# A change to a kernel

A Trainium2 kernel in Tile. Each change is traced through the code before it is run; then its result is given, and at the end why.

## The inputs

From the reference program:

~~~python
D_MODEL = 1024
BATCH = 1
SEQ = 512
DEPTH = 1
GRID_W = 64
N_META = 16
NA_HEADS = 8
NA_HEAD_DIM = 64
NA_WIN_ROWS = 8
NA_WIN_COLS = 16
DIFF_HEADS = 4
DIFF_HEAD_DIM = 64
NA_WIDTH = NA_HEADS * NA_HEAD_DIM
DIFF_WIDTH = DIFF_HEADS * 2 * DIFF_HEAD_DIM
N_BRANCH = 2
IN_SPLITS = (NA_WIDTH, NA_WIDTH, NA_WIDTH, DIFF_WIDTH, DIFF_WIDTH, DIFF_WIDTH, D_MODEL, D_MODEL)
IN_COLS = sum(IN_SPLITS)
D_FF = -(-(8 * D_MODEL) // (3 * 256)) * 256
Q_BLOCK = 128
ROPE_THETA = 10000.0
NORM_EPS = 1e-6
SUBLN_EPS = 1e-5
kernel_name = "hybrid_natten_diffattn_gated_block"
_drawn_inputs = setup_inputs
def setup_inputs(seed: int = 0) -> dict:
    key = jax.random.key(seed)
    ks = jax.random.split(key, 20)
    f32 = jnp.float32
    def nrm(k, shape, scale):
        return jax.random.normal(k, shape, f32) * scale
    return {
        "x": nrm(ks[0], (BATCH, SEQ, D_MODEL), 1.0),
        "meta_tokens": nrm(ks[1], (N_META, D_MODEL), 1.0),
        "mix_norm": 1.0 + nrm(ks[2], (DEPTH, D_MODEL), 0.02),
        "w_in": nrm(ks[3], (DEPTH, D_MODEL, IN_COLS), D_MODEL ** -0.5),
        "na_rpb": nrm(ks[4], (DEPTH, NA_HEADS, 2 * NA_WIN_ROWS - 1, 2 * NA_WIN_COLS - 1), 0.1),
        "lambda_q1": nrm(ks[5], (DEPTH, DIFF_HEAD_DIM), 0.1),
        "lambda_k1": nrm(ks[6], (DEPTH, DIFF_HEAD_DIM), 0.1),
        "lambda_q2": nrm(ks[7], (DEPTH, DIFF_HEAD_DIM), 0.1),
        "lambda_k2": nrm(ks[8], (DEPTH, DIFF_HEAD_DIM), 0.1),
        "diff_subln": 1.0 + nrm(ks[9], (DEPTH, 2 * DIFF_HEAD_DIM), 0.02),
        "w_na_out": nrm(ks[10], (DEPTH, NA_WIDTH, D_MODEL), NA_WIDTH ** -0.5),
        "w_diff_out": nrm(ks[11], (DEPTH, DIFF_WIDTH, D_MODEL), DIFF_WIDTH ** -0.5),
        "w_o": nrm(ks[12], (DEPTH, D_MODEL, D_MODEL), D_MODEL ** -0.5),
        "ffn_norm": 1.0 + nrm(ks[13], (DEPTH, D_MODEL), 0.02),
        "w_gate": nrm(ks[14], (DEPTH, D_MODEL, D_FF), D_MODEL ** -0.5),
        "w_up": nrm(ks[15], (DEPTH, D_MODEL, D_FF), D_MODEL ** -0.5),
        "w_down": nrm(ks[16], (DEPTH, D_FF, D_MODEL), D_FF ** -0.5),
        "final_norm": 1.0 + nrm(ks[17], (D_MODEL,), 0.02),
    }
def setup_inputs(seed=0):
    import zlib
    import numpy as np
    out = dict(_drawn_inputs(seed))
    spreads = {}
    factors = {'mix_norm': 3.299,
     'na_rpb': 8.0,
     'lambda_q1': 8.0,
     'lambda_k2': 3.286,
     'diff_subln': 5.661,
     'ffn_norm': 3.968,
     'final_norm': 2.868}
    for name, (base, spread) in spreads.items():
        noise = np.random.default_rng([zlib.crc32(name.encode()), seed]).standard_normal(out[name].shape)
        drawn = base * np.exp(spread * noise) if base else spread * noise
        out[name] = __import__('jax').numpy.asarray(drawn.astype(out[name].dtype))
    for name, factor in factors.items():
        out[name] = (out[name] * factor).astype(out[name].dtype)
    return out
~~~

## The kernel

This version passes the check below. Parts that the changes do not touch are left out, as marked.

~~~python
import math
from contextlib import ExitStack
import numpy as np
import concourse.bass as bass
import concourse.tile as tile
from concourse import mybir
from concourse.masks import make_identity
F32 = mybir.dt.float32
F32R = mybir.dt.float32r
I32 = mybir.dt.int32
AF = mybir.ActivationFunctionType
ALU = mybir.AluOpType
AX = mybir.AxisListType
PSUM = bass.MemoryType.PSUM
P = 128
D = 1024
KT = D // P
T = 512
NMETA = 16
LT = T + NMETA
HALF = LT // 2
GRID_W = 64
ROWS = T // GRID_W
NCH = 4
CB = GRID_W // NCH
D_FF = 2816
NF = D_FF // P
EPS = 1e-6
SUB_EPS = 1e-5
LAM_INIT = 0.8 - 0.6 * math.exp(-0.3 * 0)
KCOL = [0, 128, 272, 400]
MCOL = 256
NA_RANGE = [(0, 272), (0, 400), (128, 528), (256, 528)]
NA_CHUNKS = [[0, 1], [0, 1, 2], [1, 2, 3], [2, 3]]
BM_OFF = [0, 272, 672, 1072]
BM_W = 1344
NEG = -1.0e30
POOL_MOD, POOL_SET = 2, ()
FILL_A = 1.4
WARM = 3
FILL_B = 1.4
class Kernel:
    def __init__(self, tc, aps):
        self.tc = tc
        self.nc = tc.nc
        self.a = aps
        self.slot = 0
        self.pend = {}
        self.credit = 0.0
# ... lines 50 to 66 left out
        self.wemit = 0
# ... lines 68 to 70 left out
    def wload(self, i, parts=1):
        src, nk = self.pieces[i]
        raw = self.wp.tile([P, 8, P], F32, name="wraw", tag="wraw", bufs=3)
        self.wraw[i] = raw
        h = nk // parts
        return [lambda k=k: self.nc.sync.dma_start(raw[:, k:k + h], src[:, k:k + h])
                for k in range(0, nk, h)]
    def wsplit(self, i, parts=1, eng=None):
        nc = self.nc
        nk = self.pieces[i][1]
        raw = self.wraw.pop(i)
        hi = self.wp.tile([P, 8, P], F32R, name="whi", tag="whi", bufs=2)
        lo = self.wp.tile([P, 8, P], F32R, name="wlo", tag="wlo", bufs=2)
        if eng is None:
            eng = nc.gpsimd if 3 <= i < 40 and i % POOL_MOD in POOL_SET else nc.vector
        h = nk // parts
        for k in range(0, nk, h):
            nc.scalar.copy(hi[:, k:k + h], raw[:, k:k + h])
            eng.tensor_tensor(out=lo[:, k:k + h], in0=raw[:, k:k + h], in1=hi[:, k:k + h].bitcast(F32),
                              op=ALU.subtract)
        self.wt[i] = (hi, lo)
    def wnext(self):
        i = self.wtake
        for j in range(i, min(i + 4, len(self.pieces))):
            if j not in self.wt and j not in self.wraw and j >= self.wemit:
                for d in self.wload(j):
                    d()
                self.wemit = j + 1
        for j in range(i, min(i + 2, len(self.pieces))):
            if j in self.wraw:
                self.wsplit(j)
        self.wtake += 1
        return self.wt.pop(i)
    def mm3(self, outs, wh, wl, rhs, start, stop):
        nc = self.nc
        n = len(outs)
        for i in range(n):
            nc.tensor.matmul(outs[i], wh, rhs[i][0], start=start, stop=False)
        for i in range(n):
            nc.tensor.matmul(outs[i], wh, rhs[i][1], start=False, stop=False)
        for i in range(n):
            nc.tensor.matmul(outs[i], wl, rhs[i][0], start=False, stop=stop)
    def pj(self, name):
        return self.pjp.tile([P, T], F32, name=name, tag="pj")
    def split(self, hi, lo, src):
        self.nc.scalar.copy(hi, src)
        self.nc.vector.tensor_sub(lo, src, hi.bitcast(F32))
    def rsqrt(self, ms, eps, by=None):
        nc = self.nc
        p, n = ms.shape[0], ms.shape[1]
        m = self.sm.tile([P, 8], F32, name="rs_m", tag="rs_m", bufs=2)[:p, :n]
        t = self.sm.tile([P, 8], F32, name="rs_t", tag="rs_t", bufs=2)[:p, :n]
        y = self.sm.tile([P, 8], I32, name="rs_y", tag="rs_y", bufs=2)[:p, :n]
        if by is None:
            nc.vector.tensor_scalar(out=m, in0=ms, scalar1=eps, scalar2=None, op0=ALU.add)
        else:
            nc.vector.scalar_tensor_tensor(out=m, in0=by, scalar=eps, in1=ms, op0=ALU.mult, op1=ALU.add)
        nc.vector.tensor_scalar(out=y, in0=m.bitcast(I32), scalar1=1, scalar2=None,
                                op0=ALU.logical_shift_right)
        nc.vector.tensor_scalar(out=y, in0=y, scalar1=-1, scalar2=0x5F3759DF, op0=ALU.mult, op1=ALU.add)
        y = y.bitcast(F32)
        for _ in range(3):
            nc.vector.scalar_tensor_tensor(out=t, in0=y, scalar=-0.5, in1=y, op0=ALU.mult, op1=ALU.mult)
            nc.vector.tensor_tensor(out=t, in0=t, in1=m, op=ALU.mult)
            nc.vector.scalar_tensor_tensor(out=y, in0=t, scalar=1.5, in1=y, op0=ALU.add, op1=ALU.mult)
        return y
    def mean_sq(self, ps, sqs, w, n, ones):
        for c in range(n):
            for i, sq in enumerate(sqs):
                self.nc.tensor.matmul(ps[:w, c:c + 1], sq[:, c * w:(c + 1) * w], ones[:, 0:1],
                                      start=i == 0, stop=i == len(sqs) - 1)
    def diag(self, dst, y, w, n):
        self.nc.vector.tensor_tensor(out=dst, in0=self.ident[:w, :w].unsqueeze(1).to_broadcast([w, n, w]),
                                     in1=y.unsqueeze(2).to_broadcast([w, n, w]), op=ALU.mult)
    def fill(self, us):
        self.credit += us
        while self.credit > 0:
            c = next(self.stream, None)
            if c is None:
                self.credit = 0.0
                return
            self.credit -= c
    def drain_until(self, cond):
        while not cond():
            self.credit -= next(self.stream)
    def setup(self):
        nc, a = self.nc, self.a
        cp, at = self.cp, self.attn
# ... lines 159 to 162 left out
        vec = cp.tile([P, 25], F32, name="vec")
        nc.gpsimd.dma_start(vec, a["vec"])
        self.g1, self.g2, self.g3 = vec[:, 0:8], vec[:, 8:16], vec[:, 16:24]
        A1 = self.A1
        self.xh = A1.tile([P, KT, LT], F32R, name="xh")
        self.xl = A1.tile([P, KT, LT], F32R, name="xl")
        xr = []
        for tag in ("ath", "atl"):
            xb = at.tile([P, 4, LT], F32, name="xr", tag=tag, bufs=1)
            xr += [xb[:, i] for i in range(4)]
        w0 = self.wload(0, 2)
        self.wemit = 1
# ... lines 175 to 179 left out
        wz = at.tile([P, T], F32, name="wz", tag="o", bufs=2)
        nc.vector.memset(wz, 0.0)
        pz = self.pj("pz")
        for _ in range(WARM):
            nc.tensor.matmul(pz, wz[:, :P], wz, start=True, stop=True)
        self.wsplit(0, 2)
        for k in range(KT):
            nc.scalar.activation(self.xh[:, k], xr[k], AF.Copy, scale=self.g1[:, k:k + 1])
            nc.vector.scalar_tensor_tensor(out=self.xl[:, k], in0=xr[k],
                                           scalar=self.g1[:, k:k + 1], in1=self.xh[:, k].bitcast(F32),
                                           op0=ALU.mult, op1=ALU.subtract)
        sa = at.tile([P, LT], F32, name="sa", tag="w", bufs=2)
        ssq = at.tile([P, LT], F32, name="ssq", tag="w", bufs=2)
        nc.gpsimd.tensor_tensor(out=sa, in0=xr[0], in1=xr[0], op=ALU.mult)
        for k in (1, 2):
            sq = at.tile([P, LT], F32, name="sq", tag="e", bufs=3)
# ... lines 196 to 198 left out
        for k in (4, 5, 6, 7):
            sq = at.tile([P, LT], F32, name="sq", tag="e", bufs=3)
            nc.scalar.activation(sq, xr[k], AF.Square)
            nc.vector.tensor_tensor(out=ssq, in0=ssq, in1=sq, op=ALU.add)
        self.ssq = (sa, ssq)
        self.ones_d = cp.tile([P, 1], F32, name="ones_d")
        nc.gpsimd.memset(self.ones_d, 1.0 / D)
        self.ones_h = cp.tile([P, 1], F32, name="ones_h")
        nc.gpsimd.memset(self.ones_h, 1.0 / P)
        self.ones = cp.tile([P, P], F32, name="ones")
        nc.gpsimd.memset(self.ones, 1.0)
        self.ident = cp.tile([P, P], F32, name="ident")
        make_identity(nc, self.ident)
        self.cos = self.attn.tile([P, LT], F32, name="cos")
        self.sin = self.attn.tile([P, LT], F32, name="sin")
        nc.gpsimd.dma_start(self.cos, a["rope"][0])
        nc.gpsimd.dma_start(self.sin, a["rope"][1])
        lv = self.sm.tile([P, 4, 64], F32, name="lv")
        nc.gpsimd.dma_start(lv, a["lam"].partition_broadcast(P))
        self.mask = at.tile([P, 3, 48], F32, name="mask")
        nc.gpsimd.dma_start(self.mask, a["mask"])
        self.aM = [at.tile([P, T], F32R, name=f"aM{i}") for i in range(2)]
        self.VM = [at.tile([P, 2, P], F32R, name=f"VM{i}") for i in range(2)]
        for t in self.aM + self.VM:
            nc.gpsimd.memset(t.bitcast(F32), 0.0)
        self.gs = cp.tile([P, 1], F32, name="gs")
        nc.gpsimd.tensor_scalar(out=self.gs, in0=vec[:, 24:25], scalar1=1.0 - LAM_INIT,
                                scalar2=None, op0=ALU.mult)
        self.lv = lv
        self.R = A1.tile([P, LT], F32, name="R")
        self.na = 0
        self.nv = 0
    def stats(self, later):
        nc = self.nc
        W = 88
        ms = self.pj("ms")
        self.mean_sq(ms, self.ssq, W, 6, self.ones_d)
        y = self.rsqrt(ms[:W, 0:6], EPS)
        yield 1.3
        dg = self.attn.tile([P, LT], F32, name="dg", tag="e", bufs=3)
        self.diag(dg[:W].rearrange("p (c q) -> p c q", c=6), y, W, 6)
        yield 2.0
        for i in range(2):
            s = slice(i * HALF, (i + 1) * HALF)
            rp = self.pj("rp")
            nc.tensor.matmul(rp[:, :HALF], self.ones[:W], dg[:W, s], start=True, stop=True)
            nc.scalar.copy(self.R[:, s], rp[:, :HALF])
            nc.vector.tensor_tensor(out=self.cos[:, s], in0=self.cos[:, s], in1=self.R[:, s], op=ALU.mult)
            nc.vector.tensor_tensor(out=self.sin[:, s], in0=self.sin[:, s], in1=self.R[:, s], op=ALU.mult)
        for fn in later:
            fn()
        lt = self.sm.tile([P, 2, 64], F32, name="lt")
        le = self.sm.tile([P, 2], F32, name="le")
        self.nlam = self.cp.tile([P, 1], F32, name="nlam")
        for i in range(2):
            nc.vector.tensor_tensor_reduce(out=lt[:, i], in0=self.lv[:, 2 * i], in1=self.lv[:, 2 * i + 1],
                                           scale=1.0, scalar=0.0, op0=ALU.mult, op1=ALU.add,
                                           accum_out=le[:, i:i + 1])
        nc.scalar.activation(le, le, AF.Exp)
        nc.vector.tensor_tensor(out=self.nlam, in0=le[:, 1:2], in1=le[:, 0:1], op=ALU.subtract)
        nc.vector.tensor_scalar(out=self.nlam, in0=self.nlam, scalar1=-LAM_INIT, scalar2=None, op0=ALU.add)
        yield 1.0
    def dense_full(self, name, outs):
        wh, wl = self.wnext()
        ps = [self.pj(name + "0"), self.pj(name + "1")]
        outs += [p[:, :HALF] for p in ps]
        for k in range(KT):
            self.mm3(outs, wh[:, k], wl[:, k],
                     [(self.xh[:, k, i * HALF:(i + 1) * HALF], self.xl[:, k, i * HALF:(i + 1) * HALF])
                      for i in range(2)], k == 0, k == KT - 1)
            if k < KT - 1:
                yield 0.7
    def dense_real(self, name, outs):
        wh, wl = self.wnext()
        ps = self.pj(name)
        outs.append(ps)
        o = v2(ps)
        for k in range(KT):
            self.mm3([o], wh[:, k], wl[:, k], [(rcols(self.xh[:, k]), rcols(self.xl[:, k]))],
                     k == 0, k == KT - 1)
            if k < KT - 1:
                yield 0.65
    def gate_block(self, dst, between=None):
        o = []
        n = 0
        for c in self.dense_real("pg", o):
            yield c
            n += 1
            if n == 4 and between is not None:
                yield from between
        self.nc.vector.tensor_tensor(out=v2(dst), in0=v2(o[0]), in1=rcols(self.R), op=ALU.mult)
        yield 0.65
    def stack_q(self, qhl, st):
        nc = self.nc
        for c in range(2):
            r = slice(64 * c, 64 * c + 64)
            qs = self.attn.tile([P, T], F32R, name="qs", tag="qs", bufs=3)
            nc.sync.dma_start(qs.bitcast(F32)[0:64], qhl.bitcast(F32)[r, 0])
            nc.sync.dma_start(qs.bitcast(F32)[64:128], qhl.bitcast(F32)[r, 1])
            st["q"].append(qs)
    def stack_k(self, khl, st):
        nc = self.nc
        for c in range(2):
            r = slice(64 * c, 64 * c + 64)
            kd = self.attn.tile([P, 2, LT], F32R, name="kd", tag="kd", bufs=3)
            nc.sync.dma_start(kd.bitcast(F32)[0:64], khl.bitcast(F32)[r])
            nc.sync.dma_start(kd.bitcast(F32)[64:128], khl.bitcast(F32)[r])
            st["k"].append(kd)
    def v_dense(self, st):
        nc = self.nc
        outs = []
        yield from self.dense_full("pv", outs)
        vt = self.stg.tile([P, LT], F32, name="vt", tag="vt", bufs=1)
        for i in range(2):
            s = slice(i * HALF, (i + 1) * HALF)
            nc.vector.tensor_tensor(out=vt[:, s], in0=outs[i], in1=self.R[:, s], op=ALU.mult)
        st["vt"] = vt
        yield 0.7
    def v_transpose(self, st, diff):
        nc = self.nc
        vt = st["vt"]
        tp = self.tp.tile([P, T], F32, name="tpv", tag="tp")
        for c in range(NCH):
            nc.tensor.transpose(tp[:, c * P:(c + 1) * P], vt[:, KCOL[c]:KCOL[c] + P], self.ident)
        vhl = self.attn.tile([P, 8, P], F32R, name="vhl", tag="vhl", bufs=2)
        vm = self.VM[self.nv % 2]
        self.nv += 1
        if diff:
            vh, vl = vhl[:, 0:4], vhl[:, 4:8]
            tv = tp.rearrange("p (c e) -> p c e", c=4)
            self.split(vh, vl, tv)
        else:
            tv = tp.rearrange("p (c e) -> p c e", c=8)
            self.split(vhl[:, :, 0:64], vhl[:, :, 64:128], tv)
        yield 0.45
        mp = self.tp.tile([P, T], F32, name="mpv", tag="tp")
        nc.tensor.transpose(mp[0:NMETA, :P], vt[:, MCOL:MCOL + NMETA], self.ident)
        if diff:
            nc.scalar.copy(vm[0:16, 0], mp[0:16, :P])
            nc.vector.tensor_sub(vm[64:80, 0], mp[0:16, :P], vm[0:16, 0].bitcast(F32))
            nc.scalar.copy(vm[32:48, 0], vm[0:16, 0].bitcast(F32))
        else:
            mv = mp[0:16, :P].rearrange("p (h e) -> p h e", h=2)
            nc.scalar.copy(vm[0:16, :, 0:64], mv)
            nc.vector.tensor_sub(vm[0:16, :, 64:128], mv, vm[0:16, :, 0:64].bitcast(F32))
            nc.scalar.copy(vm[32:48], vm[0:16].bitcast(F32))
        st["v"] = vhl
        st["vm"] = vm
        yield 0.1
    def rope(self, raw, hl, cos, sin, n):
        nc = self.nc
        sw = self.attn.tile([P, LT], F32, name="sw", tag="sw", bufs=2)
        for i in range(4):
            j = i ^ 1
            nc.sync.dma_start(sw[32 * i:32 * i + 32, :n], raw[32 * j:32 * j + 32, :n])
        shp = (lambda t: v2(t)) if n == T else (lambda t: t)
        nc.vector.tensor_tensor(out=shp(raw[:, :n]), in0=shp(raw[:, :n]), in1=cos, op=ALU.mult)
        nc.vector.tensor_tensor(out=shp(sw[:, :n]), in0=shp(sw[:, :n]), in1=sin, op=ALU.mult)
        nc.vector.tensor_tensor(out=raw[:, :n], in0=raw[:, :n], in1=sw[:, :n], op=ALU.add)
        self.split(hl[:, 0], hl[:, 1], raw[:, :n])
    def k_dense(self, u, st, diff, defer=None):
        nc = self.nc
        outs = []
        yield from self.dense_full("pk", outs)
        khl = self.stg.tile([P, 2, LT], F32R, name="khl", tag="khl", bufs=1)
        raw = self.stg.tile([P, LT], F32, name="raw", tag="raw", bufs=2)
        for i in range(2):
            s = slice(i * HALF, (i + 1) * HALF)
            if diff:
                nc.scalar.copy(raw[:, s], outs[i])
            else:
                nc.vector.tensor_tensor(out=raw[:, s], in0=outs[i], in1=self.R[:, s], op=ALU.mult)
        def rest():
            if diff:
                self.rope(raw, khl, self.cos, self.sin, LT)
            else:
                self.split(khl[:, 0], khl[:, 1], raw)
            self.stack_k(khl, st)
        if defer is None:
            rest()
        else:
            defer.append(rest)
        yield 0.7
    def q_dense(self, u, st, diff, defer=None):
        nc = self.nc
        outs = []
        yield from self.dense_real("pq", outs)
        ps = outs[0]
        qhl = self.stg.tile([P, 2, T], F32R, name="qhl", tag="qhl", bufs=1)
        raw = self.stg.tile([P, LT], F32, name="raw", tag="raw", bufs=2)[:, :T]
        if diff:
            nc.scalar.activation(raw, ps, AF.Copy, scale=0.125)
        else:
            nc.vector.scalar_tensor_tensor(out=v2(raw), in0=v2(ps), scalar=0.125, in1=rcols(self.R),
                                           op0=ALU.mult, op1=ALU.mult)
        def rest():
            if diff:
                self.rope(raw, qhl, rcols(self.cos), rcols(self.sin), T)
            else:
                self.split(qhl[:, 0], qhl[:, 1], raw)
            self.stack_q(qhl, st)
            st["ready"] = True
        if defer is None:
            rest()
        else:
            defer.append(rest)
        yield 0.65
    def at_tiles(self, st):
        st["ath"] = self.attn.tile([P, NCH, T], F32R, name="ath", tag="ath", bufs=1)
        st["atl"] = self.attn.tile([P, NCH, T], F32R, name="atl", tag="atl", bufs=1)
        st["mp"] = self.mp.tile([P, T], F32, name="mp", tag="mp")
    def meta_evac(self, mp, third):
        nc = self.nc
        am = self.aM[self.na % 2]
        self.na += 1
        nc.scalar.copy(am[0:16], mp[0:16])
        nc.vector.tensor_sub(am[32:48], mp[0:16], am[0:16].bitcast(F32))
        if third:
            nc.scalar.copy(am[64:80], am[0:16].bitcast(F32))
        return am
    def d_scores(self, h, st, s):
        nc, at = self.nc, self.attn
        b, c = s // 2, s % 2
        q = slice(b * P, (b + 1) * P)
        if s == 0:
            st["l1"] = self.sm.tile([P, 4], F32, name="l1", tag="l1", bufs=2)
        if c == 0:
            st["l"] = self.sm.tile([P, 2], F32, name="l", tag="l", bufs=4)
            st["e"] = []
        l = st["l"]
        sc = self.sp.tile([P, 2, 512], F32, name="s", tag="s")
# ... lines 430 to 434 left out
        m = self.sm.tile([P, 1], F32, name="m", tag="m", bufs=4)
        nc.vector.tensor_reduce(out=m, in_=sc[:, :, :HALF], op=ALU.max, axis=AX.XY, negate=True)
        e = at.tile([P, LT], F32, name="e", tag="e", bufs=3)
# ... lines 438 to 440 left out
        if c == 1:
            r = self.sm.tile([P, 1], F32, name="r", tag="r", bufs=4)
# ... lines 443 to 446 left out
            w = at.tile([P, LT], F32, name="w", tag="w", bufs=2)
            nc.vector.scalar_tensor_tensor(out=w, in0=e, scalar=r, in1=st["e"][0], op0=ALU.mult, op1=ALU.add)
            self.at_slot(2, lambda: self.d_transpose(h, st, b, w))
    def d_transpose(self, h, st, b, w):
# ... lines 451 to 455 left out
        tp = self.tp.tile([P, T], F32, name="tp", tag="tp")
# ... lines 457 to 463 left out
    def d_pv(self, h, st, am):
# ... lines 465 to 471 left out
        o = self.attn.tile([P, T], F32, name="o", tag="o", bufs=2)
        nc.scalar.copy(o, pv)
        sq = self.attn.tile([P, LT], F32, name="sqh", tag="e", bufs=3)
        nc.scalar.activation(sq[:, :T], o, AF.Square)
        self.at_slot(1, lambda: self.d_norm1(h, st, o, sq))
    def d_norm1(self, h, st, o, sq):
        ms = self.pj("msh")
        self.mean_sq(ms, [sq[:, :T]], P, 4, self.ones_h)
        y = self.rsqrt(ms[:, 0:4], SUB_EPS, st["l1"])
        dg = self.attn.tile([P, LT], F32, name="dg", tag="e", bufs=3)
        self.diag(dg[:, :T].rearrange("p (c q) -> p c q", c=4), y, P, 4)
        self.at_slot(1, lambda: self.d_norm2(h, o, dg))
    def d_norm2(self, h, o, dg):
        nc = self.nc
        rp = self.pj("rph")
        nc.tensor.matmul(rp, self.ones, dg[:, :T], start=True, stop=True)
        nc.vector.scalar_tensor_tensor(out=self.od[:, h], in0=o, scalar=self.gs[:, 0:1], in1=rp,
                                       op0=ALU.mult, op1=ALU.mult)
    def build_bm(self, head):
        nc, a = self.nc, self.a
        tt = self.attn.tile([P, ROWS, 48], F32, name="toep", tag="toep", bufs=1)
        nc.gpsimd.dma_start(tt, a["rpb"][head])
        bm = self.attn.tile([P, BM_W], F32, name="bm", tag="bm", bufs=2)
# ... lines 495 to 507 left out
    def n_scores(self, u, st, s):
        nc, at = self.nc, self.attn
# ... lines 510 to 514 left out
        if b % 2 == 0:
            st["sc"] = self.sp.tile([P, 2, 512], F32, name="s", tag="s")
# ... lines 517 to 519 left out
        e = at.tile([P, LT], F32, name="en", tag="e", bufs=3)
        m = self.sm.tile([P, 1], F32, name="m", tag="m", bufs=4)
        l = self.sm.tile([P, 2], F32, name="l", tag="l", bufs=4)
# ... lines 523 to 527 left out
        w = at.tile([P, LT], F32, name="w", tag="w", bufs=2)
        nc.vector.tensor_scalar(out=w[:, :n], in0=e[:, :n], scalar1=l[:, 1:2], scalar2=None, op0=ALU.mult)
        self.at_slot(2, lambda: self.n_transpose(u, st, hd, b, w))
    def n_transpose(self, u, st, hd, b, w):
# ... lines 532 to 536 left out
        tp = self.tp.tile([P, T], F32, name="tp", tag="tp")
# ... lines 538 to 548 left out
    def n_pv(self, u, st, hd, am, ath, atl):
# ... lines 550 to 558 left out
        if hd == 0:
            st["on"] = self.attn.tile([P, T], F32, name="on", tag="o", bufs=2)
        on = st["on"]
        r = slice(64 * hd, 64 * hd + 64)
        tmp = self.attn.tile([P, LT], F32, name="otmp", tag="e", bufs=3)
        nc.scalar.copy(tmp[r, :T], pv[64:128])
        nc.vector.tensor_tensor(out=on[r], in0=pv[0:64], in1=tmp[r, :T], op=ALU.add)
        if hd == 1:
            self.split(self.onh[:, u], self.onl[:, u], on)
            if u == 3:
                st["done"] = True
    def at_slot(self, d, fn):
        self.pend.setdefault(self.slot + d, []).append(fn)
    def dense_unit(self, i):
        diff = i % 2 == 0
        u = i // 2
        st = self.sts[i]
        st.update(q=[], k=[])
        yield from self.k_dense(u, st, diff)
        yield from self.q_dense(u, st, diff)
        yield from self.v_dense(st)
        yield from self.gate_block(self.gates[:, i], self.v_transpose(st, diff))
    def dense_first(self):
        st = self.sts[0]
        st.update(q=[], k=[])
        later = []
        yield from self.k_dense(0, st, True, later)
        yield from self.q_dense(0, st, True, later)
        g = self.stats(later)
        for n, c in enumerate(self.v_dense(st)):
            if n in (2, 5):
                next(g)
            if n == 6:
                next(g)
        yield from self.gate_block(self.gates[:, 0], self.v_transpose(st, True))
    def stream_a(self):
        for i in range(1, 8):
            while self.cur < i - 1:
                yield None
            yield from self.dense_unit(i)
        while self.cur < 7:
            yield None
        self.sstg.close()
        X2 = self.sM2.enter_context(self.tc.tile_pool(name="M2", bufs=1, side="right"))
        self.m2 = X2.tile([P, KT, T], F32, name="m2")
        for m in range(8):
            yield from self.gate_block(self.m2[:, m])
        yield from self.diff_out()
    def diff_out(self):
# ... lines 608 to 610 left out
        odh = self.attn.tile([P, NCH, T], F32R, name="odh", tag="ath", bufs=1)
        odl = self.attn.tile([P, NCH, T], F32R, name="odl", tag="atl", bufs=1)
# ... lines 613 to 625 left out
    def run(self):
        tc, nc, a = self.tc, self.nc, self.a
        es = ExitStack()
        self.cp = es.enter_context(tc.tile_pool(name="cp", bufs=1))
        self.sm = es.enter_context(tc.tile_pool(name="sm", bufs=1))
        self.wp = es.enter_context(tc.tile_pool(name="wp", bufs=1))
        sA2 = ExitStack()
        A2 = sA2.enter_context(tc.tile_pool(name="A2", bufs=1))
        self.od = A2.tile([P, 4, T], F32, name="od")
        self.onh = A2.tile([P, 4, T], F32R, name="onh")
        self.onl = A2.tile([P, 4, T], F32R, name="onl")
        self.gates = A2.tile([P, 8, T], F32, name="gates")
        sA1 = ExitStack()
        self.A1 = sA1.enter_context(tc.tile_pool(name="A1", bufs=1))
        sat = ExitStack()
        self.attn = sat.enter_context(tc.tile_pool(name="attn", bufs=1))
        self.sstg = ExitStack()
        self.stg = self.sstg.enter_context(tc.tile_pool(name="stg", bufs=1, side="right"))
        self.sM2 = ExitStack()
        sps = ExitStack()
        self.pjp = sps.enter_context(tc.tile_pool(name="pjp", bufs=3, space=PSUM))
        self.tp = sps.enter_context(tc.tile_pool(name="tp", bufs=2, space=PSUM))
        self.mp = sps.enter_context(tc.tile_pool(name="mp", bufs=1, space=PSUM))
        self.sp = sps.enter_context(tc.tile_pool(name="sp", bufs=1, space=PSUM))
# ... lines 650 to 654 left out
        for _ in self.dense_first():
# ... lines 656 to 679 left out
        for _ in self.stream:
# ... lines 681 to 687 left out
    def phase_b(self, sA2):
        tc, nc, a = self.tc, self.nc, self.a
        with ExitStack() as top:
            self.pjp = top.enter_context(tc.tile_pool(name="pjb", bufs=8, space=PSUM))
            X = top.enter_context(tc.tile_pool(name="X", bufs=1, side="right"))
            x1 = X.tile([P, KT, T], F32, name="x1")
            bt = top.enter_context(tc.tile_pool(name="bt", bufs=1, side="right"))
            sX = ExitStack()
            XG = sX.enter_context(tc.tile_pool(name="XG", bufs=1, side="right"))
            xgh = XG.tile([P, KT, T], F32R, name="xgh")
            xgl = XG.tile([P, KT, T], F32R, name="xgl")
# ... lines 699 to 701 left out
            M = sM.enter_context(tc.tile_pool(name="M", bufs=1))
            mh = M.tile([P, KT, T], F32R, name="mh")
            ml = M.tile([P, KT, T], F32R, name="ml")
# ... lines 705 to 719 left out
            ssq = bt.tile([P, T], F32, name="ssq2", tag="ssq", bufs=1)
            for m in range(KT):
# ... lines 722 to 725 left out
                nc.vector.tensor_tensor(out=x1[:, m], in0=x1[:, m], in1=po, op=ALU.add)
                nc.scalar.activation(xgh[:, m], x1[:, m], AF.Copy, scale=self.g2[:, m:m + 1])
                nc.vector.scalar_tensor_tensor(out=xgl[:, m], in0=x1[:, m], scalar=self.g2[:, m:m + 1],
                                               in1=xgh[:, m].bitcast(F32), op0=ALU.mult, op1=ALU.subtract)
                sq = self.sum_sq(bt, ssq, x1[:, m], m)
            sM.close()
            sA2.close()
            sG = ExitStack()
            G = sG.enter_context(tc.tile_pool(name="G", bufs=1))
            gh = G.tile([P, NF, T], F32R, name="gh")
            gl = G.tile([P, NF, T], F32R, name="gl")
            R2 = bt.tile([P, T], F32, name="R2")
            for f in range(NF):
                pgu = []
                for j in range(2):
                    wh, wl = self.wnext()
                    ps = self.pj("pf")
                    for k in range(KT):
                        self.mm3([ps], wh[:, k], wl[:, k], [(xgh[:, k], xgl[:, k])], k == 0, k == KT - 1)
                    pgu.append(ps)
                    if f == 0 and j == 0:
                        ms = self.pj("ms2")
                        self.mean_sq(ms, (ssq, sq), P, 4, self.ones_d)
                        y = self.rsqrt(ms[:, 0:4], EPS)
                        dg = bt.tile([P, T], F32, name="dg", tag="t0", bufs=3)
                        self.diag(dg.rearrange("p (c q) -> p c q", c=4), y, P, 4)
                if f == 0:
                    rp = self.pj("rp2")
                    nc.tensor.matmul(rp, self.ones, dg, start=True, stop=True)
                    nc.scalar.copy(R2, rp)
                s = bt.tile([P, T], F32, name="s", tag="t0", bufs=3)
                u = bt.tile([P, T], F32, name="u", tag="t1", bufs=2)
                nc.vector.tensor_tensor(out=s, in0=pgu[0], in1=R2, op=ALU.mult)
                nc.scalar.activation(s, s, AF.Silu)
                nc.vector.tensor_tensor(out=u, in0=pgu[1], in1=R2, op=ALU.mult)
                nc.vector.tensor_tensor(out=u, in0=s, in1=u, op=ALU.mult)
                self.split(gh[:, f], gl[:, f], u)
            sX.close()
            W2 = top.enter_context(tc.tile_pool(name="W2", bufs=1, side="right"))
            ssq = bt.tile([P, T], F32, name="ssq3", tag="ssq", bufs=1)
            for m in range(KT - 1):
                pd = self.pj("pdn")
                for k in range(NF):
                    if k % 8 == 0:
                        wh, wl = self.wnext()
                    self.mm3([pd], wh[:, k % 8], wl[:, k % 8], [(gh[:, k], gl[:, k])], k == 0, k == NF - 1)
                nc.vector.tensor_tensor(out=x1[:, m], in0=x1[:, m], in1=pd, op=ALU.add)
                self.sum_sq(bt, ssq, x1[:, m], m)
                nc.scalar.activation(x1[:, m], x1[:, m], AF.Copy, scale=self.g3[:, m:m + 1])
            wq = []
            for p in range(3):
                raw = W2.tile([P, 8, P], F32, name=f"raw{p}")
                hi = W2.tile([P, 8, P], F32R, name=f"hi{p}")
                lo = W2.tile([P, 8, P], F32R, name=f"lo{p}")
# ... lines 780 to 784 left out
            H = T // 2
            def dense(t):
                pd = self.pj("pdh")[:, :H]
                for k in range(NF):
                    wh, wl = wq[k // 8]
                    self.mm3([pd], wh[:, k % 8], wl[:, k % 8], [(gh[:, k, t], gl[:, k, t])], k == 0, k == NF - 1)
                    yield k
                nc.vector.tensor_tensor(out=x1[:, m, t], in0=x1[:, m, t], in1=pd, op=ALU.add)
            def finish(t):
                sq = bt.tile([P, T], F32, name="sq", tag="t0", bufs=3)[:, :H]
                nc.scalar.activation(sq, x1[:, m, t], AF.Square)
                nc.scalar.activation(x1[:, m, t], x1[:, m, t], AF.Copy, scale=self.g3[:, m:m + 1])
                ms = self.pj("ms3")
                self.mean_sq(ms, (sq,), P, 2, self.ones_d)
                v = self.sm.tile([P, 2], F32, name="v3", tag="v3", bufs=2)
                y = self.sm.tile([P, 2], F32, name="y3", tag="y3", bufs=2)
                u = self.sm.tile([P, 2], F32, name="u3", tag="u3", bufs=2)
                c0 = t.start // P
                nc.vector.tensor_tensor(out=v, in0=ms[:, 0:2], in1=msa[:, c0:c0 + 2], op=ALU.add)
                nc.scalar.activation(u, v, AF.Sqrt)
                nc.vector.reciprocal(y, u)
                nc.vector.scalar_tensor_tensor(out=u, in0=y, scalar=-0.5, in1=y, op0=ALU.mult, op1=ALU.mult)
                nc.vector.tensor_tensor(out=u, in0=u, in1=v, op=ALU.mult)
                nc.vector.scalar_tensor_tensor(out=y, in0=u, scalar=1.5, in1=y, op0=ALU.add, op1=ALU.mult)
                yield
                dg = bt.tile([P, T], F32, name="dg", tag="t1", bufs=2)[:, :H]
                self.diag(dg.rearrange("p (c q) -> p c q", c=2), y, P, 2)
                rp = self.pj("rp3")[:, :H]
                nc.tensor.matmul(rp, self.ones, dg, start=True, stop=True)
                rs = bt.tile([P, T], F32, name="rs", tag="t0", bufs=3)[:, :H]
                nc.scalar.copy(rs, rp)
                for c in (0, 3, 1, 2):
                    o = x1[:, 2 * c:2 * c + 2, t]
                    eng, r = (nc.gpsimd, rs) if c == 3 else (nc.vector, rp)
                    eng.tensor_tensor(out=o, in0=o, in1=r.unsqueeze(1).to_broadcast([P, 2, H]), op=ALU.mult)
                    (nc.sync, nc.scalar)[c % 2].dma_start(
                        a["out"][2 * c:2 * c + 2, :, t].rearrange("m p t -> p m t"), o)
                yield
            for k in dense(slice(0, H)):
                if k == 3:
                    ms = self.pj("msa")
                    self.mean_sq(ms, (ssq,), P, 4, self.ones_d)
                    msa = self.sm.tile([P, 4], F32, name="msa")
                    nc.vector.tensor_scalar(out=msa, in0=ms[:, 0:4], scalar1=EPS, scalar2=None, op0=ALU.add)
            fin = finish(slice(0, H))
            for k in dense(slice(H, T)):
                if k in (4, 10):
                    next(fin)
            for _ in finish(slice(H, T)):
                pass
            sG.close()
    def sum_sq(self, bt, ssq, x, m):
        nc = self.nc
        if m == 0:
            nc.scalar.activation(ssq, x, AF.Square)
            return None
        sq = bt.tile([P, T], F32, name="sq", tag="t0", bufs=3)
        nc.scalar.activation(sq, x, AF.Square)
        if m < KT - 1:
            nc.gpsimd.tensor_tensor(out=ssq, in0=ssq, in1=sq, op=ALU.add)
        return sq
def v2(t):
    return t.rearrange("p (b n) -> p b n", b=2)
def rcols(t):
    return bass.AP(t.tensor, t.offset, [list(t.ap[0]), [272, 2], [1, 256]])
_INS = ["x", "vec", "lam", "w_in", "rope", "mask", "rpb", "w_df", "w_na", "w_o", "w_gate", "w_up", "w_down"]
def _blocks(w, nb):
    k = w.shape[0] // P
    return np.ascontiguousarray(w.reshape(k, P, nb, P).transpose(2, 1, 0, 3))
def _perm():
    j, r, c = np.meshgrid(np.arange(NCH), np.arange(ROWS), np.arange(CB), indexing="ij")
    return (r * GRID_W + j * CB + c).reshape(-1)
# ... lines 857 to 874 left out
    rope = np.stack([np.cos(ang)[i], np.sin(ang)[i] * sgn]).astype(np.float32)
# ... lines 876 to 879 left out
        st = np.clip(c - 8, 0, GRID_W - 16)
# ... lines 881 to 897 left out
def kernel(**inputs):
# ... lines 899 to 903 left out
    for name in _INS:
        t = arr[name]
        arrays[f"in_{name}_dram"] = t
        aps[name] = nc.dram_tensor(f"in_{name}_dram", t.shape, mybir.dt.from_np(t.dtype),
                                   kind="ExternalInput").ap()
    aps["out"] = nc.dram_tensor("out_0_dram", (KT, P, T), F32, kind="ExternalOutput").ap()
# ... lines 910 to 917 left out
~~~

## The check

Each version is built for the chip and then run in the instruction-level simulator with its race detector on. The run must end, and the outputs must be finite and agree with the reference within bounds. A version can fail by a data race, a semaphore race, a deadlock, NaN or inf, wrong values, a read of memory that it has not written, or a refusal by the build. The simulator fills memory that was never written with NaN and refuses most reads of bytes that still belong to an earlier tile. Tile gives a tile its slot at its first write; tiles of one tag take their slots in the order in which the code first writes them, while other ready work may be reordered; a deadlock over slots is found when the kernel is built. The race detector takes semaphore waits and drains, with what follows from them, as order. Queue order serves between TensorE's matmuls and transposes, except in the row-tile case below; on another engine it does not order a compute instruction's write after an earlier compute instruction's read, whatever the distance. It also counts as data races, when nothing orders them, two engines on one PSUM bank and 32-partition quadrant, reads included; two matmuls from different row tiles of one tiling mode into one bank and quadrant; and two Pool instructions in which different Q7 cores both read or both write the same 16 partitions, the cores being counted from each operand's start partition. A wait on an engine's compute instruction covers its earlier compute instructions. Most reads of SBUF or PSUM bytes last written under another tensor's name are refused, padding included.

## Change 1, to the kernel above

~~~diff
--- before.py
+++ after.py
@@ -38,6 +38,7 @@
 POOL_MOD, POOL_SET = 2, ()
 FILL_A = 1.4
 WARM = 3
+ST_N = (0, 1, 2, 2, 2, 6)
 FILL_B = 1.4
 class Kernel:
     def __init__(self, tc, aps):
@@ -134,11 +135,11 @@
             nc.vector.tensor_tensor(out=t, in0=t, in1=m, op=ALU.mult)
             nc.vector.scalar_tensor_tensor(out=y, in0=t, scalar=1.5, in1=y, op0=ALU.add, op1=ALU.mult)
         return y
-    def mean_sq(self, ps, sqs, w, n, ones):
+    def mean_sq(self, ps, sq, w, n, ones):
         for c in range(n):
-            for i, sq in enumerate(sqs):
-                self.nc.tensor.matmul(ps[:w, c:c + 1], sq[:, c * w:(c + 1) * w], ones[:, 0:1],
-                                      start=i == 0, stop=i == len(sqs) - 1)
+            self.nc.tensor.matmul(ps[:w, c:c + 1], sq[:, c * w:(c + 1) * w], ones[:, 0:1],
+                                  start=True, stop=True)
+            yield
     def diag(self, dst, y, w, n):
         self.nc.vector.tensor_tensor(out=dst, in0=self.ident[:w, :w].unsqueeze(1).to_broadcast([w, n, w]),
                                      in1=y.unsqueeze(2).to_broadcast([w, n, w]), op=ALU.mult)
@@ -183,11 +184,20 @@
         for _ in range(WARM):
             nc.tensor.matmul(pz, wz[:, :P], wz, start=True, stop=True)
         self.wsplit(0, 2)
+        for d in self.wload(1):
+            d()
+        self.wemit = 2
+        self.cos = at.tile([P, LT], F32, name="cos")
+        self.sin = at.tile([P, LT], F32, name="sin")
         for k in range(KT):
             nc.scalar.activation(self.xh[:, k], xr[k], AF.Copy, scale=self.g1[:, k:k + 1])
-            nc.vector.scalar_tensor_tensor(out=self.xl[:, k], in0=xr[k],
-                                           scalar=self.g1[:, k:k + 1], in1=self.xh[:, k].bitcast(F32),
-                                           op0=ALU.mult, op1=ALU.subtract)
+            x = nc.vector.scalar_tensor_tensor(out=self.xl[:, k], in0=xr[k],
+                                               scalar=self.g1[:, k:k + 1], in1=self.xh[:, k].bitcast(F32),
+                                               op0=ALU.mult, op1=ALU.subtract)
+        self.last_x = getattr(x, "ins", x)
+        self.wsplit(1)
+        nc.sync.dma_start(self.cos, a["rope"][0])
+        nc.sync.dma_start(self.sin, a["rope"][1])
         sa = at.tile([P, LT], F32, name="sa", tag="w", bufs=2)
         ssq = at.tile([P, LT], F32, name="ssq", tag="w", bufs=2)
         nc.gpsimd.tensor_tensor(out=sa, in0=xr[0], in1=xr[0], op=ALU.mult)
@@ -200,7 +210,8 @@
             sq = at.tile([P, LT], F32, name="sq", tag="e", bufs=3)
             nc.scalar.activation(sq, xr[k], AF.Square)
             nc.vector.tensor_tensor(out=ssq, in0=ssq, in1=sq, op=ALU.add)
-        self.ssq = (sa, ssq)
+        nc.vector.tensor_tensor(out=ssq, in0=ssq, in1=sa, op=ALU.add)
+        self.ssq = ssq
         self.ones_d = cp.tile([P, 1], F32, name="ones_d")
         nc.gpsimd.memset(self.ones_d, 1.0 / D)
         self.ones_h = cp.tile([P, 1], F32, name="ones_h")
@@ -209,10 +220,6 @@
         nc.gpsimd.memset(self.ones, 1.0)
         self.ident = cp.tile([P, P], F32, name="ident")
         make_identity(nc, self.ident)
-        self.cos = self.attn.tile([P, LT], F32, name="cos")
-        self.sin = self.attn.tile([P, LT], F32, name="sin")
-        nc.gpsimd.dma_start(self.cos, a["rope"][0])
-        nc.gpsimd.dma_start(self.sin, a["rope"][1])
         lv = self.sm.tile([P, 4, 64], F32, name="lv")
         nc.gpsimd.dma_start(lv, a["lam"].partition_broadcast(P))
         self.mask = at.tile([P, 3, 48], F32, name="mask")
@@ -232,7 +239,9 @@
         nc = self.nc
         W = 88
         ms = self.pj("ms")
-        self.mean_sq(ms, self.ssq, W, 6, self.ones_d)
+        for c, _ in enumerate(self.mean_sq(ms, self.ssq, W, 6, self.ones_d)):
+            if c % 2 == 1:
+                yield 0.7
         y = self.rsqrt(ms[:W, 0:6], EPS)
         yield 1.3
         dg = self.attn.tile([P, LT], F32, name="dg", tag="e", bufs=3)
@@ -250,10 +259,11 @@
         lt = self.sm.tile([P, 2, 64], F32, name="lt")
         le = self.sm.tile([P, 2], F32, name="le")
         self.nlam = self.cp.tile([P, 1], F32, name="nlam")
-        for i in range(2):
-            nc.vector.tensor_tensor_reduce(out=lt[:, i], in0=self.lv[:, 2 * i], in1=self.lv[:, 2 * i + 1],
-                                           scale=1.0, scalar=0.0, op0=ALU.mult, op1=ALU.add,
-                                           accum_out=le[:, i:i + 1])
+        with self.tc.issue_after(self.last_x):
+            for i in range(2):
+                nc.vector.tensor_tensor_reduce(out=lt[:, i], in0=self.lv[:, 2 * i], in1=self.lv[:, 2 * i + 1],
+                                               scale=1.0, scalar=0.0, op0=ALU.mult, op1=ALU.add,
+                                               accum_out=le[:, i:i + 1])
         nc.scalar.activation(le, le, AF.Exp)
         nc.vector.tensor_tensor(out=self.nlam, in0=le[:, 1:2], in1=le[:, 0:1], op=ALU.subtract)
         nc.vector.tensor_scalar(out=self.nlam, in0=self.nlam, scalar1=-LAM_INIT, scalar2=None, op0=ALU.add)
@@ -476,11 +486,13 @@
         self.at_slot(1, lambda: self.d_norm1(h, st, o, sq))
     def d_norm1(self, h, st, o, sq):
         ms = self.pj("msh")
-        self.mean_sq(ms, [sq[:, :T]], P, 4, self.ones_h)
+        for _ in self.mean_sq(ms, sq, P, 4, self.ones_h):
+            self.fill(0.6)
+            self.credit -= 0.6
         y = self.rsqrt(ms[:, 0:4], SUB_EPS, st["l1"])
         dg = self.attn.tile([P, LT], F32, name="dg", tag="e", bufs=3)
         self.diag(dg[:, :T].rearrange("p (c q) -> p c q", c=4), y, P, 4)
-        self.at_slot(1, lambda: self.d_norm2(h, o, dg))
+        self.at_slot(2, lambda: self.d_norm2(h, o, dg))
     def d_norm2(self, h, o, dg):
         nc = self.nc
         rp = self.pj("rph")
@@ -582,15 +594,17 @@
         st = self.sts[0]
         st.update(q=[], k=[])
         later = []
-        yield from self.k_dense(0, st, True, later)
-        yield from self.q_dense(0, st, True, later)
+        for _ in self.k_dense(0, st, True, later):
+            pass
+        for _ in self.q_dense(0, st, True, later):
+            pass
         g = self.stats(later)
-        for n, c in enumerate(self.v_dense(st)):
-            if n in (2, 5):
+        for n, _ in enumerate(self.v_dense(st)):
+            for _ in range(ST_N.count(n)):
                 next(g)
-            if n == 6:
-                next(g)
-        yield from self.gate_block(self.gates[:, 0], self.v_transpose(st, True))
+        for _ in self.gate_block(self.gates[:, 0], self.v_transpose(st, True)):
+            pass
+        yield 0.0
     def stream_a(self):
         for i in range(1, 8):
             while self.cur < i - 1:
@@ -727,7 +741,7 @@
                 nc.scalar.activation(xgh[:, m], x1[:, m], AF.Copy, scale=self.g2[:, m:m + 1])
                 nc.vector.scalar_tensor_tensor(out=xgl[:, m], in0=x1[:, m], scalar=self.g2[:, m:m + 1],
                                                in1=xgh[:, m].bitcast(F32), op0=ALU.mult, op1=ALU.subtract)
-                sq = self.sum_sq(bt, ssq, x1[:, m], m)
+                self.sum_sq(bt, ssq, x1[:, m], m, KT)
             sM.close()
             sA2.close()
             sG = ExitStack()
@@ -735,6 +749,7 @@
             gh = G.tile([P, NF, T], F32R, name="gh")
             gl = G.tile([P, NF, T], F32R, name="gl")
             R2 = bt.tile([P, T], F32, name="R2")
+            held = []
             for f in range(NF):
                 pgu = []
                 for j in range(2):
@@ -742,24 +757,25 @@
                     ps = self.pj("pf")
                     for k in range(KT):
                         self.mm3([ps], wh[:, k], wl[:, k], [(xgh[:, k], xgl[:, k])], k == 0, k == KT - 1)
+                        if f == 0 and j == 1 and k < 4:
+                            if k == 0:
+                                ms = self.pj("ms2")
+                                msg = self.mean_sq(ms, ssq, P, 4, self.ones_d)
+                            next(msg)
                     pgu.append(ps)
-                    if f == 0 and j == 0:
-                        ms = self.pj("ms2")
-                        self.mean_sq(ms, (ssq, sq), P, 4, self.ones_d)
-                        y = self.rsqrt(ms[:, 0:4], EPS)
-                        dg = bt.tile([P, T], F32, name="dg", tag="t0", bufs=3)
-                        self.diag(dg.rearrange("p (c q) -> p c q", c=4), y, P, 4)
                 if f == 0:
+                    y = self.rsqrt(ms[:, 0:4], EPS)
+                    dg = bt.tile([P, T], F32, name="dg", tag="t0", bufs=3)
+                    self.diag(dg.rearrange("p (c q) -> p c q", c=4), y, P, 4)
+                held.append((f, pgu))
+                if f == 0:
+                    continue
+                if f == 1:
                     rp = self.pj("rp2")
                     nc.tensor.matmul(rp, self.ones, dg, start=True, stop=True)
                     nc.scalar.copy(R2, rp)
-                s = bt.tile([P, T], F32, name="s", tag="t0", bufs=3)
-                u = bt.tile([P, T], F32, name="u", tag="t1", bufs=2)
-                nc.vector.tensor_tensor(out=s, in0=pgu[0], in1=R2, op=ALU.mult)
-                nc.scalar.activation(s, s, AF.Silu)
-                nc.vector.tensor_tensor(out=u, in0=pgu[1], in1=R2, op=ALU.mult)
-                nc.vector.tensor_tensor(out=u, in0=s, in1=u, op=ALU.mult)
-                self.split(gh[:, f], gl[:, f], u)
+                while held:
+                    self.glu(bt, R2, gh, gl, *held.pop(0))
             sX.close()
             W2 = top.enter_context(tc.tile_pool(name="W2", bufs=1, side="right"))
             ssq = bt.tile([P, T], F32, name="ssq3", tag="ssq", bufs=1)
@@ -770,7 +786,7 @@
                         wh, wl = self.wnext()
                     self.mm3([pd], wh[:, k % 8], wl[:, k % 8], [(gh[:, k], gl[:, k])], k == 0, k == NF - 1)
                 nc.vector.tensor_tensor(out=x1[:, m], in0=x1[:, m], in1=pd, op=ALU.add)
-                self.sum_sq(bt, ssq, x1[:, m], m)
+                self.sum_sq(bt, ssq, x1[:, m], m, KT - 1)
                 nc.scalar.activation(x1[:, m], x1[:, m], AF.Copy, scale=self.g3[:, m:m + 1])
             wq = []
             for p in range(3):
@@ -795,7 +811,8 @@
                 nc.scalar.activation(sq, x1[:, m, t], AF.Square)
                 nc.scalar.activation(x1[:, m, t], x1[:, m, t], AF.Copy, scale=self.g3[:, m:m + 1])
                 ms = self.pj("ms3")
-                self.mean_sq(ms, (sq,), P, 2, self.ones_d)
+                for _ in self.mean_sq(ms, sq, P, 2, self.ones_d):
+                    yield
                 v = self.sm.tile([P, 2], F32, name="v3", tag="v3", bufs=2)
                 y = self.sm.tile([P, 2], F32, name="y3", tag="y3", bufs=2)
                 u = self.sm.tile([P, 2], F32, name="u3", tag="u3", bufs=2)
@@ -811,38 +828,45 @@
                 self.diag(dg.rearrange("p (c q) -> p c q", c=2), y, P, 2)
                 rp = self.pj("rp3")[:, :H]
                 nc.tensor.matmul(rp, self.ones, dg, start=True, stop=True)
-                rs = bt.tile([P, T], F32, name="rs", tag="t0", bufs=3)[:, :H]
-                nc.scalar.copy(rs, rp)
-                for c in (0, 3, 1, 2):
-                    o = x1[:, 2 * c:2 * c + 2, t]
-                    eng, r = (nc.gpsimd, rs) if c == 3 else (nc.vector, rp)
-                    eng.tensor_tensor(out=o, in0=o, in1=r.unsqueeze(1).to_broadcast([P, 2, H]), op=ALU.mult)
-                    (nc.sync, nc.scalar)[c % 2].dma_start(
-                        a["out"][2 * c:2 * c + 2, :, t].rearrange("m p t -> p m t"), o)
+                for i, (c, n) in enumerate(((0, 1), (1, 1), (2, 2), (4, 2), (6, 2))):
+                    o = x1[:, c:c + n, t]
+                    nc.vector.tensor_tensor(out=o, in0=o, in1=rp.unsqueeze(1).to_broadcast([P, n, H]), op=ALU.mult)
+                    (nc.sync, nc.scalar)[i % 2].dma_start(
+                        a["out"][c:c + n, :, t].rearrange("m p t -> p m t"), o)
                 yield
             for k in dense(slice(0, H)):
                 if k == 3:
                     ms = self.pj("msa")
-                    self.mean_sq(ms, (ssq,), P, 4, self.ones_d)
+                    msg = self.mean_sq(ms, ssq, P, 4, self.ones_d)
+                if 3 <= k < 7:
+                    next(msg)
+                if k == 7:
                     msa = self.sm.tile([P, 4], F32, name="msa")
                     nc.vector.tensor_scalar(out=msa, in0=ms[:, 0:4], scalar1=EPS, scalar2=None, op0=ALU.add)
             fin = finish(slice(0, H))
             for k in dense(slice(H, T)):
-                if k in (4, 10):
+                if k in (4, 5, 6, 13):
                     next(fin)
             for _ in finish(slice(H, T)):
                 pass
             sG.close()
-    def sum_sq(self, bt, ssq, x, m):
+    def glu(self, bt, R2, gh, gl, f, pgu):
+        nc = self.nc
+        s = bt.tile([P, T], F32, name="s", tag="t0", bufs=3)
+        u = bt.tile([P, T], F32, name="u", tag="t1", bufs=2)
+        nc.vector.tensor_tensor(out=s, in0=pgu[0], in1=R2, op=ALU.mult)
+        nc.scalar.activation(s, s, AF.Silu)
+        nc.vector.tensor_tensor(out=u, in0=pgu[1], in1=R2, op=ALU.mult)
+        nc.vector.tensor_tensor(out=u, in0=s, in1=u, op=ALU.mult)
+        self.split(gh[:, f], gl[:, f], u)
+    def sum_sq(self, bt, ssq, x, m, n):
         nc = self.nc
         if m == 0:
             nc.scalar.activation(ssq, x, AF.Square)
-            return None
-        sq = bt.tile([P, T], F32, name="sq", tag="t0", bufs=3)
-        nc.scalar.activation(sq, x, AF.Square)
-        if m < KT - 1:
-            nc.gpsimd.tensor_tensor(out=ssq, in0=ssq, in1=sq, op=ALU.add)
-        return sq
+        else:
+            sq = bt.tile([P, T], F32, name="sq", tag="t0", bufs=3)
+            nc.scalar.activation(sq, x, AF.Square)
+            (nc.gpsimd if m < n - 1 else nc.vector).tensor_tensor(out=ssq, in0=ssq, in1=sq, op=ALU.add)
 def v2(t):
     return t.rearrange("p (b n) -> p b n", b=2)
 def rcols(t):
~~~

### Trace

1. The hunks in order.
 - Constant `ST_N`.
 - `mean_sq` becomes a generator over one `sq`, one matmul per trip.
 - Setup: `wload(1)`, `wemit = 2`, `wsplit(1)`. `cos`/`sin` tiles are made earlier and loaded on sync. `last_x` is kept. `sa` is added into `ssq` on Vector.
 - `stats`: yields inside the matmul loop; `issue_after` around the lambda reductions.
 - `d_norm1`: `fill` between matmuls, raw `sq` passed; `d_norm2` moves to slot +2.
 - `dense_first`: loops swallow the yields, `ST_N` counts drive `g`, one final yield.
 - Phase B: `sum_sq` takes `n`. `ms2` is interleaved with f=0, j=1. `held` delays the `glu` of f=0 by one f. `ms3` and `msa` are spread out. The final scaling is all on Vector in five chunks; `rs` is gone.

2. Is every generator `mean_sq` driven to its end?
 - `stats` enumerates it.
 - `d_norm1` loops over it.
 - `ms2`: `next(msg)` at k=0,1,2,3 is four calls for n=4. Each call emits a matmul before yielding, so columns 0..3 are written before `rsqrt(ms[:, 0:4])`.
 - `msa`: calls at k=3,4,5,6, and the read is at k=7.
 - `finish` loops over it.
 No column is read unwritten.

3. `stats` against `ST_N`. The yields are: after c=1, c=3, c=5 (three), 1.3, 2.0, 1.0, six in all. `ST_N.count(n)` gives 1 at n=0, 1 at n=1, 3 at n=2, 1 at n=6, also six. At n=2 the calls do c=4,5; then rsqrt; then `dg`. At n=6 the call writes `R`, scales `cos`/`sin` and runs `later`. `dense_full` yields n=0..6, then k=7 is emitted and `vt` reads `self.R`. `R` is therefore emitted first, and no StopIteration arises.

4. PSUM slots in `dense_first`: `pj` has 3. `pk0`, `pk1`, `pq` fill them. `pv0`, `pv1` take the two freed by the copies into `raw`, and `ms` (first written after k=0 of pv) takes the one freed by q's activation. These evacuations go to `raw` (bufs=2), so both proceed without `later`. The two `rp` tiles then follow `ms` in the third slot, each released by its `scalar.copy`. `pv0`/`pv1` wait only for `R`. No cycle.

5. Do the `ms` starts, now placed between open pv groups, clear their bits? The Trainium skill's PSUM page says a first matmul clears the written-bits of its own 2 KiB bank on the quadrants it touches. `ms` is its own `[P, T]` F32 tile, 2048 bytes, a full bank, so the pv and pf banks keep their bits. Columns inside `ms` are single-matmul groups, and the cleared bits of earlier columns leave their data in place. Closed.

6. Weights. After `wsplit(0, 2)`, `wload(1)` sets `wraw[1]` and `wsplit(1)` moves it to `wt[1]`.
 - First `wnext`: i=0, j=0,1 are in `wt`, and 2,3 load since `wemit` is 2. raw3 reuses raw0's slot, already read by its split. Neither 0 nor 1 is split again. Piece 0 is returned.
 - Second: i=1 loads 4 and splits 2 into the hi/lo slot of piece 0, whose matmuls were emitted before.
 No piece is skipped or doubled in these calls.

7. `cos` and `sin` are written by the sync DMA in setup, and first read in the sixth `stats` step through the same tiles. `ssq` gets `sa` from Vector after the k=7 addition. `sa` comes from Pool, with cross-engine waits made by Tile. Lines 196-198 are left out, but the old code summed both halves with an accumulating pair and the new sum is the same. `ssq` columns: 6·88 = 528 = LT. Values agree.

8. `issue_after(self.last_x)`: the anchor is the k=7 Vector subtraction, traced earlier, and the block contains Vector instructions only. The edge points backward in program order, and the subtraction depends on nothing in the block. It adds order and removes no wait for `lv` or `le`; since the subtraction depends on nothing in the block, it closes no cycle.

9. `d_norm1` with `fill`. Does the stream exhaust `pj` while `msh` is open? Entering with credit c0 ≤ 0: the first fill may run one 0.7 chunk, leaving c0−0.1, then −0.6 makes c0−0.7. The next adds 0.6, is not positive, and runs nothing. So at most about one chunk runs. The stream holds at most two `pj` tiles, having emitted the evacuation of older ones first, and `msh` is the third. A None chunk sets credit to 0, then −0.6; the next fill reaches 0 and stops. `drain_until` follows the same conditions as before. The callers of the pended functions are in left-out lines of run; the printed stream body never calls them, so re-entry is not shown.

10. `d_norm2` one slot later. `dg` (tag "e", bufs 3) lives two slots. `sqh` ends at norm1. Beside `dg`, each natten slot opens one `en` that ends at its `w`. Three slots suffice. If a later `en` waits for `dg`, the matmul in `d_norm2` depends on `dg` and a `pj` slot only, not on that `en`. `o` (bufs 2) is one per unit, so `o` and `on` coexist.

11. Does `diff_out` read `od` too early? The last differential unit is i=6; unit 7 follows. `d_norm2` lands a few slots into unit 7, while the stream must first emit eight gate blocks of 5.2 each after `cur` reaches 7. `diff_out` comes after about 41.6 of credit. Run's slot loop is left out, but one extra slot is small against that. `st["l1"]` has two buffers and is read in norm1, unmoved.

12. `dense_first` now yields once; the loop body at the caller is partly left out, so nothing follows from it.

13. Phase B `held`. At f=0: `pf`×2 and `ms2`. At f=1: two more `pf`, then `rp2`. Six of eight banks. `dg` (t0, bufs 3) is the only live t0 tile then. `R2` is written at f=1 before `glu` of f=0, then f=1. At f=2 through f=21, one pop each. All 22 columns of `gh`/`gl` are written before `sX.close()`.

14. `sum_sq`: with n=8, m=1..6 on Pool and m=7 on Vector, so all eight are in `ssq`. With n=7, m=6 is on Vector, and block 7 arrives through `ms3` plus `msa`. Same sum. A Pool-then-Vector update of `ssq` is a tracked dependency, and all operands are SBUF.

15. `finish`: yields after c=0, c=1, after `y`, and at the end. `next(fin)` at k=4,5,6,13 is four calls; the fourth stores the outputs. Chunks (0,1),(1,1),(2,2),(4,2),(6,2) cover 0..7 once. `rp` is read by Vector only, as its sole PSUM operand, which is legal; Pool no longer touches this step. The second half's add goes to columns 256..511, apart from the stores of 0..255.

16. Weighing: no fault was found in the printed code. The riskiest new access is the stream work between the `msh` matmuls, closed by `self.credit -= 0.6` and the three `pj` slots. The next is `R` before `vt`, closed by the count of six. What remains is the unseen slot loop in run. The forecast is a pass.

Verdict before the run: it passes the check (chance of passing: 87 in 100).

### Result

The version passed the check.

## Why change 1 passed

A near version read memory that it had not written, or went out of bounds:

~~~text
RuntimeError: Attempt to read data for sbuf tensor R_195 (id: 43) accessed memory that's uninitialized
~~~

From that version to this one:

~~~diff
--- before.py
+++ after.py
@@ -39,5 +39,5 @@
 FILL_A = 1.4
 WARM = 3
-ST_N = (10, 11, 12, 13, 16, 17)
+ST_N = (0, 1, 2, 2, 2, 6)
 FILL_B = 1.4
 class Kernel:
@@ -600,15 +600,9 @@
             pass
         g = self.stats(later)
-        n = 8
-        for c in self.v_dense(st):
-            if n in ST_N:
+        for n, _ in enumerate(self.v_dense(st)):
+            for _ in range(ST_N.count(n)):
                 next(g)
-            n += 1
-        gb = self.gate_block(self.gates[:, 0], self.v_transpose(st, True))
-        for c in gb:
-            if n in ST_N:
-                next(g)
-            n += 1
-        assert next(g, None) is None
+        for _ in self.gate_block(self.gates[:, 0], self.v_transpose(st, True)):
+            pass
         yield 0.0
     def stream_a(self):
~~~

`v_dense` evacuates its two projections with `in1=self.R[:, s]` before its last yield, while `R` is written only in the sixth step of `stats`. The change adds three yields inside the matmul loop, so `stats` now has six steps and they must all fall inside the seven yields of `dense_full`. `ST_N = (0, 1, 2, 2, 2, 6)` gives one call at n=0, one at n=1, three at n=2 and one at n=6. That sixth call issues `nc.scalar.copy(self.R[:, s], rp[:, :HALF])` before `v_dense` resumes for k=7 and `vt`.

The near version numbered the yields from 8. Its calls at 10, 11, 12 and 13 reached only the `rsqrt`. The yield after `vt` is n=15, and the calls at 16 and 17, inside `gate_block`, built `dg` and wrote `R`. The `vt` multiply was thus traced before any write of `R`, and the message names `R_195` as uninitialized; that the read was the one for `vt` is likely, since the message gives no instruction.

The deciding rule comes from the code and the message: a read traced before the tile's first write has no producer to wait for. The kernel before the change was protected by two calls at n=2 and n=5 and a third, writing `R`, at n=6.

On a chip. No chip run of this version is shown, and a pass in the simulator leaves that open.

The trace in hindsight. The forecast was right. Step 3 decided it: six calls against six yields, with `R` emitted at n=6 before `vt`. Step 16 ranked this second, behind the stream work between the `msh` matmuls.

Step 9 is false in "So at most about one chunk runs". From credit 0, a fill of 0.6 can take the 0.45 and 0.1 chunks of `v_transpose` and then a 0.65 chunk, three in all.

Steps 9, 10, 11 and 12 leaned on the left-out slot loop of `run` or on left-out bodies. The pass settles, for the simulator, the doubts about slots, the order of `od` and the single final yield.

To carry over. When a helper generator gains yields or its `next` calls are rescheduled, count which call performs each write and check that it is traced before the first reader, here `R` before the `vt` multiply in `v_dense`.
